# A change to a kernel

A Trainium2 kernel in Tile for eight cores. Each change is traced through the code before it is run; then its result is given, and at the end why.

## The inputs

From the reference program:

~~~python
D_MODEL = 2048
BATCH = 1
SEQ = 256
DEPTH = 1
DIFF_HEADS = 8
DIFF_QK_DIM = 64
DIFF_V_DIM = 2 * DIFF_QK_DIM
DIFF_DIM = DIFF_HEADS * DIFF_V_DIM
Q_BLOCK = 128
RWKV_HEADS = 16
RWKV_HEAD_DIM = 64
RWKV_DIM = RWKV_HEADS * RWKV_HEAD_DIM
DECAY_LORA = 64
AAA_LORA = 64
GATE_LORA = 160
RWKV_IN = 3 * RWKV_DIM + 2 * DECAY_LORA + 2 * AAA_LORA + GATE_LORA
N_MEM = 256
MEM_HEADS = 4
MEM_HEAD_DIM = 256
MEM_DIM = MEM_HEADS * MEM_HEAD_DIM
N_BRANCH = 3
BRANCH_DIM = 1024
D_FF = 5632
CONV_WIDTH = 3
N_IN = 3 * DIFF_DIM + RWKV_IN + MEM_DIM + N_BRANCH * D_MODEL
NORM_EPS = 1e-6
LNX_EPS = 64e-5
kernel_name = "hybrid_diffattn_rwkv7_memxattn_convglu_encoder"
_first_inputs = setup_float32
_narrow_inputs = setup_float32
~~~

## The kernel

This version passes the check below. Parts that the changes do not touch are left out, as marked.

~~~python
import numpy as np
import ml_dtypes
from concourse import mybir, bass
BF = mybir.dt.bfloat16
F32 = mybir.dt.float32
AF = mybir.ActivationFunctionType
OP = mybir.AluOpType
AX = mybir.AxisListType
ALL8 = ("core_a", "core_b", "hbm")
GROUPS = [list(range(8))]
DECAY = float(np.exp(-0.5))
def input_shard_spec():
# ... lines 13 to 29 left out
def _consts():
# ... lines 31 to 47 left out
    b32 = j // 32 == t // 32
# ... lines 49 to 60 left out
def kernel(tc, ins, outs):
    nc = tc.nc
    out = outs[0]
    pid_s = nc.sync.partition_id()
    pid_g = nc.gpsimd.partition_id()
# ... lines 66 to 68 left out
    slope_d = nc.inline_tensor(
# ... lines 70 to 74 left out
    with es:
        wp = es.enter_context(tc.sbuf_pool(name="wp", bufs=1))
        kp = es.enter_context(tc.sbuf_pool(name="kp", bufs=1))
# ... lines 78 to 80 left out
        def w8(shape, name, dt=BF):
            return wp.tile(shape, dt, tag="w8", bufs=9, name=name)
        def T(shape, name, dt=BF):
            return kp.tile(shape, dt, name=name)
        def E1(shape, name, dt=BF):
            return kp.tile(shape, dt, tag="e1", bufs=7, name=name)
        def E2(shape, name, dt=BF):
            return kp.tile(shape, dt, tag="e2", bufs=6, name=name)
        def scr(shape, name, dt=F32, bufs=4):
            return kp.tile(shape, dt, tag="scr", bufs=bufs, name=name)
        def t8(nm):
            return kp.tile([128, 8, 64], BF, tag="t1", bufs=17, name=nm)
        def ps(tag, shape, name, dt=F32):
            return pp.tile(shape, dt, tag=tag, bufs={"pj": 2, "at": 2, "rw": 4}[tag], name=name)
# ... lines 95 to 98 left out
        def wdma(o, i):
            ins_ = nc.sync.dma_start(out=o, in_=i)
            if len(hist) >= 3:
                tc.add_manual_dep(
                    ins_.ins,
                    hist[-3].ins.name,
# ... lines 105 to 113 left out
        V, S, G, TE = nc.vector, nc.scalar, nc.gpsimd, nc.tensor
        act = S.activation
        S.preload_act_table_set("natural_log_exp_and_others")
        cb = T([128, cb_np.shape[1]], "cb")
        def C(n, lo=0, hi=None):
            o, w = coff[n]
            return cb[:, o + lo : o + (w if hi is None else hi)]
        x0 = ins["x"][0]
        m0 = ins["mem"][0]
        win = ins["w_in"][0].rearrange("(k p) n -> p k n", p=128)
        wkv = ins["w_mem_kv"][0].rearrange("(k p) n -> p k n", p=128)
        wup = ins["w_ffn_up"][0].rearrange("(k p) n -> p k n", p=128)
# ... lines 126 to 129 left out
        nc.sync.dma_start(out=cb[:, 0:128], in_=cb_d[:, 0:128])
        rg = T([16, 128], "rg")
        nc.sync.dma_start(out=rg[:], in_=ins["attn_norm_g"][0].rearrange("(k p) -> k p", p=128))
        for q in range(4):
            for i in range(2):
                (nc.scalar if i == 0 else nc.sync).dma_start(
                    out=xt[i][:, 512 * q : 512 * q + 512], in_=x0[128 * i : 128 * i + 128, 512 * q : 512 * q + 512]
                )
        wl = w4([128, 16, 64], "w_lora")
        wdma(wl[:], win[:, :, bass.ds(lora_off(pid_s) + 6144, 64)])
        wr = {}
        def wload(nm, src, w=128):
            wr[nm] = (w4 if w == 128 else w8)([128, 16, w], "w_" + nm)
            wsplit(wr[nm], src)
        def wcol(c0):
            return win[:, :, bass.ds(pid_s * 128 + c0, 128)]
        wload("k", wcol(4096))
# ... lines 147 to 173 stand in the diff
        for a_ in range(2):
            G.dma_start(
                out=rA[4 * a_ : 4 * a_ + 1, 0:64],
                in_=mu[a_ : a_ + 1, bass.ds(lora_off(pid_g) + 3072, 64)],
            )
            G.dma_start(out=rA[4 * a_ + 1 : 4 * a_ + 4, :], in_=mur[a_, :, bass.ds(pid_g * 128, 128)])
        prow("kk", "A", [ins["rwkv_k_k"][:, :]])
# ... lines 181 to 187 stand in the diff
        G.dma_start(out=wls[:, 2:4, :], in_=ins["rwkv_a2"][0].rearrange("d r c -> r d c"))
        g2 = ins["rwkv_g2"][0]
        G.dma_start(out=wls[:, 4:6, :], in_=g2[0:128].rearrange("(s r) c -> r s c", r=64))
# ... lines 191 to 214 stand in the diff
        I32 = mybir.dt.int32
        def newton(ss, n, scale, eps, nm, tok=None):
            v = T([128, n], nm + "_v", F32)
            y_ = T([128, n], nm + "_y", F32)
            t_ = T([128, n], nm + "_t", F32)
            if tok is None:
                V.tensor_scalar(v[:], ss, scale, eps, op0=OP.mult, op1=OP.add if eps > 1e-20 else OP.max)
            else:
                V.scalar_tensor_tensor(v[:], ss, scale, tok[0], op0=OP.mult, op1=OP.mult)
                V.tensor_scalar(v[:], v[:], eps, None, op0=OP.add)
# ... lines 225 to 227 left out
            V.tensor_scalar(y_[:].bitcast(I32), y_[:].bitcast(I32), 0x5F3759E0, None, op0=OP.add)
            for _ in range(2):
                V.tensor_tensor(t_[:], y_[:], y_[:], op=OP.mult)
                V.scalar_tensor_tensor(t_[:], t_[:], -0.5, v[:], op0=OP.mult, op1=OP.mult)
                V.scalar_tensor_tensor(y_[:], t_[:], 1.5, y_[:], op0=OP.add, op1=OP.mult)
            if tok is not None:
                V.tensor_tensor(y_[:], y_[:], tok[1], op=OP.mult)
            return y_
        def rowsum(po_, sq, nh):
            o_, _ = coff["bones"]
            r_ = C("ones", 0, 1) if nh == 1 else cb[:, o_ : o_ + 128 : 64]
            TE.matmul(po_, sq, r_, start=True, stop=True)
        def bcast(po_, col):
            TE.matmul(po_, col.broadcast_to([128, 128]), identf[:], start=True, stop=True)
        def bcast_heads(po_, cols, nm):
            ex = T([128, 4, 64], nm + "_ex", F32)
            V.tensor_copy(ex[:], cols.unsqueeze(2).broadcast_to([128, 4, 64]))
# ... lines 245 to 249 left out
        def bc2(ap):
            return ap.unsqueeze(1).broadcast_to([128, 2, 256])
        def proj(po, w, c0, n, act_t):
            for kt in range(16):
                TE.matmul(po, w[:, kt, c0 : c0 + n], act_t[:, kt, :], start=kt == 0, stop=kt == 15)
        def send(cc, sem, dst, src, pat="R p f -> S p R f"):
            inc = cc.remote_dma_broadcast_einops(dst, src, remote_sem=sem, repeat=pat)
# ... lines 257 to 259 left out
        V.tensor_copy(identf[:], C("ident"))
# ... lines 261 to 264 left out
        prg = ps("at", [128, 16], "prg", BF)
        TE.transpose(prg[:], rg[:], cb[0:16, 0:16])
# ... lines 267 to 269 left out
        for q in range(2):
            for i in range(2):
                sq = scr([128, 1024], "xsq", BF)
                act(sq[:], xt[i][:, 1024 * q : 1024 * q + 1024], AF.Square, accum_out=xss[:, i, q : q + 1])
        xg = w8([128, 16, 256], "xg")
        xpt = []
        for kg in range(4):
            pt = ps("rw", [128, 4, 256], "xpt", BF)
            xpt.append(pt)
            for j in range(4):
                kt = 4 * kg + j
                for i in range(2):
                    TE.transpose(pt[:, j, 128 * i : 128 * i + 128], xt[i][:, 128 * kt : 128 * kt + 128], ident)
            V.tensor_tensor(
                xg[:, 4 * kg : 4 * kg + 4, :], pt[:],
                ga_f[:, 4 * kg : 4 * kg + 4].unsqueeze(2).broadcast_to([128, 4, 256]), op=OP.mult,
# ... lines 286 to 288 left out
        rs_x = T([128, 2], "rs_x", F32)
        act(xs2[:], xs2[:], AF.Ln, scale=1.0 / 2048, bias=cons[:])
        act(rs_x[:], xs2[:], AF.Exp, scale=-0.5)
        po = ps("pj", [128, 256], "po_l")
        proj(po[0:64, :], wl, 0, 64, xg)
        prA = ps("at", [128, 16], "prA", BF)
        TE.transpose(prA[:], rA[:], cb[0:16, 0:16])
        pbc = ps("at", [128, 256], "x_pbc")
        for i in range(2):
            bcast(pbc[:, 128 * i : 128 * i + 128], rs_x[:, i : i + 1])
# ... lines 299 to 308 stand in the diff
        V.tensor_scalar(muc[:], muc[:], -1.0, 1.0, op0=OP.mult, op1=OP.add)
        def mix(dst, po, n, m0_, m1_, c0_, bi):
            pb = pbuf[bi]
            V.tensor_tensor(pb[0:n, 1:257], po, rb_x[0:n, :], op=OP.mult)
            t_ = scr([128, 256], "mixt")
            act(t_[0:n], pb[0:n, 1:257], AF.Copy, scale=c0_)
            V.scalar_tensor_tensor(t_[0:n], pb[0:n, 0:256], m0_, t_[0:n], op0=OP.mult, op1=OP.add)
            V.scalar_tensor_tensor(dst, pb[0:n, 2:258], m1_, t_[0:n], op0=OP.mult, op1=OP.add)
        lmine = T([64, 256], "lmine")
        mix(lmine[:], po[0:64, :], 64, pfA[0:64, 0:1], pfA[0:64, 4:5], muc[0:64, 0:1], 0)
# ... lines 319 to 323 left out
        V.tensor_scalar(kah[:, 1:2], PF("ka"), -0.5, 1.0, op0=OP.mult, op1=OP.add)
# ... lines 325 to 327 left out
        V.tensor_tensor(rsx2[:], rs_x[:], rs_x[:], op=OP.mult)
        half = pid_v % 2
        rsq_x = T([128, 2], "rsq_x", F32)
        V.tensor_copy(rsq_x[:, 0:1], rs_x[:, bass.ds(half, 1)])
        V.tensor_copy(rsq_x[:, 1:2], rsx2[:, bass.ds(half, 1)])
        xq2 = w8([128, 2, 16, 128], "xq2")
        xq, xql = xq2[:, 0], xq2[:, 1]
        def xq_part(kg):
            V.tensor_copy(xq[:, 4 * kg : 4 * kg + 4, :], xg[:, 4 * kg : 4 * kg + 4, bass.ds(half * 128, 128)])
            for j in range(4):
                kt = 4 * kg + j
                V.scalar_tensor_tensor(
                    xql[:, kt, :], xpt[kg][:, j, bass.ds(half * 128, 128)], ga_f[:, kt : kt + 1], xq[:, kt, :],
                    op0=OP.mult, op1=OP.subtract,
                )
        rkv = {}
        def rproj(i, nm, mid=None):
            po = ps("pj", [128, 256], "po_" + nm)
            proj(po[:], wr[nm], 0, 128, xg)
            d_ = T([128, 256], "t_" + nm)
            mix(d_[:], po[:], 128, pfA[:, 1 + i : 2 + i], pfA[:, 5 + i : 6 + i], muc[:, 1 + i : 2 + i], (i + 1) % 2)
            rkv[nm] = d_
        rproj(1, "k")
        kT = rkv["k"]
        kkr = T([128, 256], "kkr")
        V.tensor_scalar(kkr[:], kT[:], PF("kk"), None, op0=OP.mult)
        ksq = scr([128, 256], "ksq", BF)
        act(ksq[:], kkr[:], AF.Square)
        rproj(0, "r")
        rT = rkv["r"]
# ... lines 358 to 367 stand in the diff
        def HP(f, pre=(), opens=False, done=None):
            H.append((f, pre, opens, done))
        def LC(*steps):
            L.append([list(steps), 0])
        def F(n=1):
            for _ in range(n):
                st_["it"] += 1
                if H:
                    f, pre, opens, done = H[0]
                    if all(p in tok for p in pre) and not (opens and st_["pj"] >= 2):
                        H.pop(0)
                        st_["pj"] += 1 if opens else 0
                        f()
                        if done:
                            tok.add(done)
                ran = 0
                for c in L:
                    if ran < 2 and c[0] and c[1] <= st_["it"]:
                        f, pre, done, wait = c[0][0]
                        if all(p in tok for p in pre):
                            c[0].pop(0)
                            f()
                            if done:
                                tok.add(done)
                            c[1] = st_["it"] + wait
                            ran += 1
        def left():
            return bool(H) or any(c[0] for c in L)
        def mm_pieces(name, shape, mms, step, pre=()):
            for a in range(0, len(mms), step):
                def run(a=a):
                    if a == 0:
                        st_[name] = ps("pj", shape, name)
                    for i in range(a, min(a + step, len(mms))):
                        o_, l_, r_, st, sp = mms[i]
                        TE.matmul(o_(st_[name]), l_, r_, start=st, stop=sp)
                HP(run, pre, a == 0, name if a + step >= len(mms) else None)
        def closes(f):
            def g():
                f()
                st_["pj"] -= 1
            return g
# ... lines 410 to 413 left out
        def mtr(kg):
            pt = ps("at", [128, 4, 256], "mpt", BF)
            for j in range(4):
                kt = 4 * kg + j
                for i in range(2):
                    TE.transpose(pt[:, j, 128 * i : 128 * i + 128], mt[i][:, 128 * kt : 128 * kt + 128], ident)
            raw = rawt[kg // 2][:, 4 * (kg % 2) : 4 * (kg % 2) + 4, :]
            act(raw, pt[:], AF.Copy)
        def mhi(kg):
            raw = rawt[kg // 2][:, 4 * (kg % 2) : 4 * (kg % 2) + 4, :]
            V.tensor_tensor(
                mg_[:, 4 * kg : 4 * kg + 4, :], raw,
                PF("gm", 4 * kg, 4).unsqueeze(2).broadcast_to([128, 4, 256]), op=OP.mult,
            )
            if kg < 2:
                for j in range(4):
                    kt = 4 * kg + j
                    lt = kp.tile([128, 256], F32, tag="lt", bufs=1, name="lt")
                    G.tensor_scalar(lt[:], raw[:, j, :], PF("gm", kt), None, op0=OP.mult)
                    G.tensor_tensor(lo[:, kt, :], lt[:], mg_[:, kt, :], op=OP.subtract)
        def mlo(kt):
# ... lines 435 to 444 stand in the diff
                w_ = w8([128, 16, 256], f"wg{n}")
                wsplit(w_, win[:, :, bass.ds(pid_s * 256 + 7584 + 2048 * n, 256)])
                wg.append(w_)
            for n in (0, 2, 1):
                wb[n] = w4([128, 8, 256], f"wb{n}")
                wdma(wb[n][:], ins["w_branch"][0, n].rearrange("(k p) n -> p k n", p=128))
            wo_l.append(w8([128, 16, 256], "wo"))
            wsplit(wo_l[0], ins["w_out"][0].rearrange("(k p) n -> p k n", p=128))
        og, mgt, box = [], [], {}
        def open1():
            og[:] = [w4([128, 8, 256], f"og{n}") for n in range(3)]
            mgt[:] = [w4([128, 8, 2, 128], f"mgt{i}") for i in range(2)]
            box["col1"] = tc.collective(
# ... lines 458 to 465 stand in the diff
        def k0():
            ms2 = T([128, 2], "ms2", F32)
            V.reduce_sum(ms2[:], mss[:], axis=AX.X)
            st_["rs_m"] = newton(ms2[:], 2, 1.0 / 2048, 1e-6, "rsm")
            r2 = T([128, 2], "rsm2", F32)
            V.tensor_tensor(r2[:], st_["rs_m"][:], st_["rs_m"][:], op=OP.mult)
            st_["rsm2"] = r2
        LC(*[(lambda q=q, i=i: msq(q, i), ("mtr3",), None, 2) for q in range(2) for i in range(2)], (k0, (), "k0", 2))
# ... lines 474 to 479 stand in the diff
        def d1():
            pqk = st_["pqk"]
            dsq = scr([128, 2, 256], "dsq", BF)
            act(dsq[:], pqk[:], AF.Square)
            for m in range(2):
                s = slice(64 * m, 64 * m + 64)
                act(dqz[s, m, :], pqk[s, 0, :], AF.Copy, scale=gq8[s])
# ... lines 487 to 491 left out
        def d2():
            pss = ps("at", [128, 4, 2], "pss")
            for a_ in range(2):
                for i in range(2):
                    rowsum(pss[:, 2 * a_ + i, :], st_["dsq"][:, a_, 128 * i : 128 * i + 128], 2)
            tk = T([128, 2, 8], "dtok", F32)
            for i, src in enumerate((rsx2, rs_x)):
                V.tensor_copy(
                    tk[:, i, :].rearrange("p (a i m) -> p a i m", a=2, i=2),
                    src[:].unsqueeze(1).unsqueeze(3).broadcast_to([128, 2, 2, 2]),
                )
            st_["drs"] = newton(pss[:].rearrange("p a b -> p (a b)"), 8, 1.0 / 64, 1e-6, "drs", (tk[:, 0, :], tk[:, 1, :]))
        def d3():
            pdk = ps("at", [128, 256], "pdk")
            bcast_heads(pdk, st_["drs"][:, 4:8], "drs")
            tk_ = scr([128, 256], "dktmp")
# ... lines 508 to 517 stand in the diff
            sq = scr([128, 2, 128], "mqsq", BF)
            act(sq[:], st_["pmq"][:], AF.Square)
            for fh in range(2):
                act(mqn[:, fh, :], st_["pmq"][:, fh, :], AF.Copy, scale=mqf[:, fh : fh + 1])
            st_["mqsq"] = sq
        def q2():
            pmr = ps("at", [128, 1], "pmr2")
            for fh in range(2):
# ... lines 526 to 539 stand in the diff
            for fh in range(2) for q in range(2) for kt in range(16)], 8, ("mlo",))
        def k1():
            sq = scr([128, 2, 256], "mksq", BF)
            act(sq[:], st_["pmk"][:], AF.Square)
            st_["mksq"] = sq
        def k2():
            pmr = ps("at", [128, 2], "pmr")
            for i in range(2):
                for fh in range(2):
                    TE.matmul(pmr[:, i : i + 1], st_["mksq"][:, fh, 128 * i : 128 * i + 128], C("ones", 0, 1), start=fh == 0, stop=fh == 1)
            st_["mrk"] = newton(pmr[:], 2, 1.0 / 256, 1e-6, "mrk", (st_["rsm2"][:], st_["rs_m"][:]))
            tk_ = scr([128, 2, 256], "mktmp")
            for fh in range(2):
                act(tk_[:, fh, :], st_["pmk"][:, fh, :], AF.Copy, scale=mqf[:, 2 + fh : 3 + fh])
            st_["mkt"] = tk_
        def k3():
            pmb = ps("at", [128, 256], "pmb")
# ... lines 557 to 559 left out
        LC((k1, ("pmk", "k0"), None, 1), (k2, (), None, 3), (closes(k3), (), "mk", 2))
        mm_pieces("pmv", [128, 2, 256], [
            ((lambda po, i=i: po[:, i, :]), mg_[:, kt, 128 * i : 128 * i + 128], wr["mv"][:, kt, :], kt == 0, kt == 15)
            for i in range(2) for kt in range(16)], 8)
        mv = T([128, 2, 256], "mv")
        def mv1():
            for i in range(2):
                act(mv[:, i, :], st_["pmv"][:, i, :], AF.Copy, scale=st_["rs_m"][:, i : i + 1])
        LC((closes(mv1), ("pmv", "k0"), "mv", 1))
        sd = C("dist").rearrange("p (a b) -> p a b", a=2)
        nlam = T([128, 1], "nlam", F32)
        def lamf():
            lpr = T([128, 2, 64], "lpr", F32)
            l4 = lamt[:].rearrange("p (a b c) -> p a b c", a=2, b=2)
# ... lines 574 to 578 left out
            V.tensor_scalar(nlam[:], nlam[:], -0.2, None, op0=OP.add)
            V.tensor_scalar(C("dist"), C("dist"), slope[:], None, op0=OP.mult)
        LC((lamf, ("mhi0",), "lam", 1))
        aT = E1([128, 2, 256], "aT")
        def da1(qt):
            p_ = ps("at", [128, 2, 256], "pss2")
# ... lines 585 to 587 left out
        def da2(qt):
            sb = scr([128, 2, 256], "dsb")
            drs = st_["drs"]
            for m in range(2):
                V.scalar_tensor_tensor(
                    sb[:, m, :], st_["pss2"][:, m, :], drs[:, 2 * qt + m : 2 * qt + m + 1], sd[:, qt, :], op0=OP.mult, op1=OP.add
# ... lines 594 to 597 left out
            e_ = scr([128, 2, 256], "de")
# ... lines 599 to 601 left out
        def da3(qt):
            e_, mx = st_["de"], st_["dmx"]
# ... lines 604 to 610 left out
            pT = ps("at", [128, 2, 128], "paT", BF)
# ... lines 612 to 615 left out
            pod = ps("at", [128, 256], "pod")
# ... lines 617 to 624 left out
            pos = ps("at", [128, 2], "pos")
# ... lines 626 to 630 left out
            ors = ps("at", [128, 256], "ors")
# ... lines 632 to 637 left out
        def ma1():
            p_ = ps("at", [128, 256], "pms2")
# ... lines 640 to 644 left out
            e_ = scr([128, 256], "me")
            act(e_[:], p_[:], AF.Exp, scale=st_["mrq"][:], bias=mx[:, 0:1], accum_out=mx[:, 1:2])
            st_["me"], st_["mmx"] = e_, mx
        def ma2():
            mx = st_["mmx"]
            V.reciprocal(mx[:, 2:3], mx[:, 1:2])
            pr_ = kp.tile([128, 256], BF, tag="ap", bufs=2, name="mpr")
            V.tensor_scalar(pr_[:], st_["me"][:], mx[:, 2:3], None, op0=OP.mult)
            st_["mpr"] = pr_
        def ma3():
            pT = ps("at", [128, 2, 128], "pmT", BF)
# ... lines 656 to 658 left out
            act(mT[:], pT[:], AF.Copy)
            st_["mT"] = mT
        def ma4():
            pom = ps("at", [128, 2, 128], "pom")
# ... lines 663 to 666 left out
            act(o_mm[:], pom[:].rearrange("p a b -> p (a b)"), AF.Copy)
            send(box["c1"], box["c1"].sems[2], og[2][:], o_mm[:])
        LC((ma1, ("mk", "mq"), None, 3), (ma2, (), None, 2), (ma3, (), None, 1), (ma4, ("mv", "open1"), "og2", 8))
        tgt = T([128, 3, 2, 256], "tgt")
        def gate_e(n, j):
            z_ = scr([128, 256], "zg")
            V.tensor_tensor(z_[:], st_[f"pg{n}{j}"][:], rb_x[:], op=OP.mult)
            act(tgt[:, n, j, :], z_[:], AF.Tanh, scale=0.5)
        for n in (0, 2, 1):
            for j in range(2):
                for a in range(2):
                    def run(n=n, j=j, a=a):
                        if a == 0:
                            st_[f"pg{n}{j}"] = ps("pj", [128, 256], "pgate")
                        for kt in range(8 * a, 8 * a + 8):
                            TE.matmul(st_[f"pg{n}{j}"][:], wg[n][:, kt, 128 * j : 128 * j + 128], xg[:, kt, :], start=kt == 0, stop=kt == 15)
                    HP(run, (), a == 0, f"pg{n}{j}" if a else None)
                LC((closes(lambda n=n, j=j: gate_e(n, j)), (f"pg{n}{j}",), f"tg{n}{j}", 1))
        msum = E2([128, 2, 256], "msum", F32)
        def branch(n, j, first):
# ... lines 687 to 692 left out
                TE.matmul(pb2[:], wb[n][:, k_, 128 * j : 128 * j + 128], r_, start=k_ == 0, stop=k_ == 7)
            if first:
                V.scalar_tensor_tensor(msum[:, j, :], tgt[:, n, j, :], 1.0, pb2[:], op0=OP.add, op1=OP.mult)
            else:
                t_ = scr([128, 256], "gt")
                V.scalar_tensor_tensor(t_[:], tgt[:, n, j, :], 1.0, pb2[:], op0=OP.add, op1=OP.mult)
                V.tensor_tensor(msum[:, j, :], msum[:, j, :], t_[:], op=OP.add)
        for n in (0, 2):
# ... lines 701 to 714 stand in the diff
        ta = E1([128, 2, 256], "ta")
        pz = ps("at", [128, 2, 256], "pz")
        pa = ps("at", [128, 2, 256], "pa")
        for d in range(2):
            TE.matmul(pz[:, d, :], wls[:, d, :], tw[:, d, :], start=True, stop=True)
        for d in range(2):
            TE.matmul(pa[:, d, :], wls[:, 2 + d, :], gl[:, 2 + d, :], start=True, stop=True)
        for d in range(2):
# ... lines 723 to 734 stand in the diff
        V.tensor_scalar(th1[:, 0, :], th1[:, 0, :], 1.0, None, op0=OP.add)
        V.tensor_tensor_scan(Lc[:, 0, :], scn[:, 0:256], th1[:, 0, :], 0.0, op0=OP.mult, op1=OP.add)
        V.tensor_scalar(th1[:, 1, :], th1[:, 1, :], 1.0, None, op0=OP.add)
        V.tensor_tensor_scan(
            Lc[:, 1, :][:, ::-1], scn[:, 256:512][:, ::-1], th1[:, 1, :][:, ::-1], 0.0, op0=OP.mult, op1=OP.add
        )
        Pi = E1([128, 2, 256], "Pi")
        iP = E1([128, 2, 256], "iP")
        F(1)
        tg = T([64, 3, 256], "tg")
        act(iP[:], Lc[:], AF.Exp, scale=DECAY / 2)
        act(Pi[:], Lc[:], AF.Exp, scale=-DECAY / 2)
        kdir = E1([128, 2, 256], "kdir")
        V.tensor_scalar(kdir[:], ta[:], kah[:, 0:1], kah[:, 1:2], op0=OP.mult, op1=OP.add)
# ... lines 749 to 757 stand in the diff
        BE, KA = t8("BE"), t8("KA")
        V.tensor_tensor(fl2(BE), fl2(ta), fl2(iP), op=OP.mult)
        AR = E2([128, 8, 2, 64], "AR")
# ... lines 761 to 767 stand in the diff
            V.tensor_tensor(
                a_[:, :, hi_ if d == 0 else lo_], pv_[:, :, lo_ if d == 0 else hi_], kk4[:, :, hi_ if d == 0 else lo_], op=OP.mult
            )
            V.tensor_tensor(AR[:, 4 * d : 4 * d + 4, 1, :], pv_, rT[:].rearrange("p (n t) -> p n t", t=64), op=OP.mult)
        V.tensor_tensor(fl2(KA), fl2(kdir), fl2(iP), op=OP.mult)
        act(tg[:], gl[:, 4:7, :], AF.Tanh, scale=0.5)
        V.tensor_scalar(tg[:], tg[:], 0.5, 0.5, op0=OP.mult, op1=OP.add)
# ... lines 775 to 786 left out
        def tr64(dst, src, plist=range(8)):
            for p in plist:
                for h in range(2):
                    s = slice(64 * h, 64 * h + 64)
                    TE.transpose(dst(p)[s], src(p)[s], cb[s, coff["ident"][0] + 64 * h : coff["ident"][0] + 64 * h + 64])
        def b8(n):
            return C(n).unsqueeze(1).broadcast_to([128, 8, 64])
        mg = C("mg")
        ma = C("ma")
        NM = E2([128, 8, 128], "NM")
        KM = E2([128, 8, 128], "KM")
        def gram(L_, dst, d):
            pg = ps("rw", [128, 4, 128], "pg")
            smm(lambda p: pg[:, p - 4 * d, :], lambda p: L_[:, p, :],
                lambda p: AR[:, p, :, :].rearrange("q a b -> q (a b)"), plist=range(4 * d, 4 * d + 4))
            V.tensor_tensor(
                dst[:, 4 * d : 4 * d + 4, :], pg[:],
                mg[:, 128 * d : 128 * d + 128].unsqueeze(1).broadcast_to([128, 4, 128]), op=OP.mult,
            )
        An = t8("An")
        pA = ps("rw", [128, 8, 64], "pA")
        smm(lambda p: pA[:, p, :], lambda p: AR[:, p, 0, :], lambda p: BE[:, p, :])
        for d in range(2):
            V.tensor_tensor(
                An[:, 4 * d : 4 * d + 4, :], pA[:, 4 * d : 4 * d + 4, :],
                ma[:, 64 * d : 64 * d + 64].unsqueeze(1).broadcast_to([128, 4, 64]), op=OP.mult,
            )
        gram(BE, NM, 0)
        gram(BE, NM, 1)
        F(1)
        N_ = NM[:, :, 0:64]
        N0, A0, L1, L1T, L2T = t8("N0"), t8("A0"), t8("L1"), t8("L1T"), t8("L2T")
# ... lines 819 to 827 stand in the diff
            pn = ps("rw", [128, 8, 64], "pn")
            smm(lambda p: pn[:, p, :], lambda p: ac_[:, p, :], lambda p: nc_[:, p, :])
            N2, A2 = t8(f"N2_{lv}"), t8(f"A2_{lv}")
            V.tensor_copy(N2[:], pn[:])
            pa_ = ps("rw", [128, 8, 64], "pa_")
            smm(lambda p: pa_[:, p, :], lambda p: nc_[:, p, :], lambda p: ac_[:, p, :])
# ... lines 834 to 839 stand in the diff
        tokB, tokK = t8("tokB"), t8("tokK")
        tokV = T([128, 4, 64], "tokV")
        def toks1():
            pt1 = ps("rw", [128, 2, 8, 64], "pt1", BF)
            tr64(lambda p: pt1[:, 0, p, :], lambda p: AR[:, p, 0, :])
            tr64(lambda p: pt1[:, 1, p, :], lambda p: BE[:, p, :])
            act(tokA[:, :, 0, :], pt1[:, 0], AF.Copy)
            act(tokB[:], pt1[:, 1], AF.Copy)
        def toks2():
            pt2 = ps("rw", [128, 12, 64], "pt2", BF)
            tr64(lambda p: pt2[:, p, :], lambda p: KA[:, p, :])
            tr64(lambda p: pt2[:, 8 + p, :], lambda p: vT[:, 64 * p : 64 * p + 64], plist=range(4))
            act(tokV[:], pt2[:, 8:12, :], AF.Copy)
            act(tokK[:], pt2[:, 0:8, :], AF.Copy)
        def toks3():
            pmv = ps("rw", [128, 8, 64], "pmv")
            smm(lambda p: pmv[:, p, :], lambda p: KM[:, p, 0:64], lambda p: tokV[:, p % 4, :])
            act(tokA[:, :, 1, :], pmv[:], AF.Copy)
        side = [toks1, toks2, toks3]
        for lv in range(3):
# ... lines 860 to 862 left out
            V.tensor_tensor(TXn[:], ptx[:], TX[:], op=OP.add)
# ... lines 864 to 868 left out
            V.tensor_tensor(Xn[:], px[:], X[:], op=OP.add)
# ... lines 870 to 873 left out
            F(2)
        py = ps("rw", [128, 8, 64], "py")
        smm(lambda p: py[:, p, :], lambda p: L1T[:, p, :], lambda p: X[:, p, :])
        pyt = ps("rw", [128, 8, 64], "pyt")
        smm(lambda p: pyt[:, p, :], lambda p: L1[:, p, :], lambda p: TX[:, p, :])
        Y1, Y1t = t8("Y1"), t8("Y1t")
        V.tensor_copy(Y1[:], py[:])
        act(Y1t[:], pyt[:], AF.Copy)
        F(2)
# ... lines 883 to 890 left out
        F(2)
        py2 = ps("rw", [128, 8, 64], "py2")
        smm(lambda p: py2[:, p, :], lambda p: L2T[:, p, :], lambda p: X[:, p, :])
        Y2 = t8("Y2")
        V.tensor_copy(Y2[:], py2[:])
        F(2)
# ... lines 897 to 910 left out
        F(2)
# ... lines 912 to 914 left out
        V.tensor_tensor(XM[:], pX[:], b8("i64"), op=OP.add)
# ... lines 916 to 919 left out
        V.tensor_tensor(Psi[:], pS[:], PC[:].unsqueeze(2).broadcast_to([128, 8, 64]), op=OP.mult)
# ... lines 921 to 926 left out
        def hop(st):
            pst = ps("rw", [128, 2, 64], "pst")
            for d, (p, nx) in enumerate(((st + 1, st + 2), (6 - st, 5 - st))):
                smm(lambda p_: pst[:, d, :], lambda p_: XM[:, p, :], lambda p_: ST[:, p, :], plist=(p,))
                V.scalar_tensor_tensor(
                    ST[:, nx, :], pst[:, d, :], PC[:, p : p + 1], Psi[:, p, :], op0=OP.mult, op1=OP.add
                )
        pY = ps("rw", [128, 4, 64], "pY")
        for h in range(2):
            s = slice(64 * h, 64 * h + 64)
            TE.matmul(pY[s].rearrange("p a b -> p (a b)"), zer[s], kkn[s], start=True, stop=False)
        hop(0)
        V.tensor_tensor(RT_[:], prt[:], AR[:, :, 1, :], op=OP.add)
# ... lines 940 to 953 left out
        F(1)
# ... lines 955 to 958 left out
        rkp = scr([128, 256], "rkp", BF)
        V.scalar_tensor_tensor(rkp[:], rT[:], PF("rk"), kT[:], op0=OP.mult, op1=OP.mult)
        pm = ps("rw", [128, 256], "pm")
        TE.matmul(pm[:], C("cent"), yb[:], start=True, stop=True)
        ysq = scr([128, 256], "ysq", BF)
        act(ysq[:], pm[:], AF.Square)
        pb_ = ps("rw", [128, 256], "pb_")
        TE.matmul(pb_[:], C("bones"), rkp[:], start=True, stop=True)
# ... lines 967 to 984 stand in the diff
        V.tensor_tensor(yc[:], yc[:], bon[:], op=OP.add)
        o_rw = T([128, 256], "o_rw")
        V.tensor_tensor(o_rw[:], yc[:], gg[:], op=OP.mult)
        send(box["c1"], box["c1"].sems[1], og[1][:], o_rw[:])
        while left():
            F(1)
        c1, col1 = box["c1"], box["col1"]
        mbh = T([128, 2, 2, 128], "mbh")
        for th in range(2):
# ... lines 994 to 998 left out
            t_ = scr([128, 2, 128], "gt1")
            V.scalar_tensor_tensor(t_[:], tgt[:, 1, :, sl], 1.0, pb2[:], op0=OP.add, op1=OP.mult)
            V.tensor_tensor(mbh[:, th], msum[:, :, sl], t_[:], op=OP.add)
            send(c1, c1.sems[3 + th], mgt[th][:].rearrange("p r a t -> p r (a t)"), mbh[:, th].rearrange("p a t -> p (a t)"))
        col1.__exit__(None, None, None)
        FT = [(0, 128), (128, 128), (256, 128), (384, 128), (512, 128), (640, 64)]
# ... lines 1005 to 1012 left out
        for q in range(6):
            nk = 3 if q < 5 else 1
            w_ = (w8 if q < 5 else w4)([128, nk, 2, 640], f"wu{q}")
            for a_ in range(2):
                wdma(w_[:, :, a_, :], wup[:, 3 * q : 3 * q + nk, bass.ds(pid_s * 704 + 5632 * a_, 640)])
            wu.append(w_)
        wrem = w4([128, 16, 2, 64], "wrem")
        for a_ in range(2):
            wdma(wrem[:, :, a_, :], wup[:, :, bass.ds(pid_s * 704 + 5632 * a_ + 640, 64)])
        wd = []
        dview = ins["w_ffn_down"][0].rearrange("(r f) n -> f r n", r=8)
        for (f0, n_) in FT:
            w_ = w4([128, 8, 256], "wd")
            wdma(w_[0:n_], dview[f0 : f0 + n_])
            wd.append(w_)
        x2 = E1([128, 2, 256], "x2")
        x2s = E1([128, 2, 256], "x2s")
        h2h = T([128, 2, 2, 128], "h2h")
        pssq = ps("rw", [128, 2], "pssq")
        for th in range(2):
            sl = slice(128 * th, 128 * th + 128)
            pw = ps("at", [128, 2, 128], "pwo")
            for j in range(2):
                TE.matmul(pw[:, j, :], xres[:, th, 128 * j : 128 * j + 128], C("ident2"), start=True, stop=False)
                for kt in range(16):
                    TE.matmul(pw[:, j, :], wo_l[0][:, kt, 128 * j : 128 * j + 128], mgt[th][:, kt // 2, kt % 2, :], start=False, stop=kt == 15)
            act(h2h[:, th, 0, :], pw[:, 0, :], AF.Copy, scale=gfh[:, 0:1])
# ... lines 1040 to 1050 left out
        for q in range(3):
            w_ = w8([128, 2, 8, 256], f"ag{q}")
            ag += [w_[:, 0], w_[:, 1]]
        ofg = [w4([128, 8, 256], f"ofg{i}") for i in range(2)]
        col3 = tc.collective(
            replica_groups=GROUPS,
            shared_outs=[ag[i][0:n_] for i, (f0, n_) in enumerate(FT)] + [o[:] for o in ofg], sems=8,
# ... lines 1058 to 1069 left out
        def up_mm(i, th=None):
            f0, n_ = FT[i]
# ... lines 1072 to 1081 left out
        def up_ev(i):
            f0, n_ = FT[i]
# ... lines 1084 to 1097 left out
            send(c3, c3.sems[i], ag[i][0:n_], ac[0:n_])
# ... lines 1099 to 1108 left out
        def down(i, t_):
            n_ = FT[i][1]
            for r_ in range(8):
                TE.matmul(pd[t_][:], ag[i][0:n_, r_, 128 * t_ : 128 * t_ + 128], wd[i][0:n_, r_, :], start=False, stop=i == 5 and r_ == 7)
        for t_ in range(2):
# ... lines 1114 to 1120 left out
        for t_ in range(2):
# ... lines 1122 to 1126 left out
            send(c3, c3.sems[6 + t_], ofg[t_][:], ofin[:, t_, :])
# ... lines 1128 to 1131 left out
~~~

## The check

Each version is built for the chip and then run in the instruction-level simulator with its race detector on. The run must end, and the outputs must be finite and agree with the reference within bounds. A version can fail by a data race, a semaphore race, a deadlock, NaN or inf, wrong values, a read of memory that it has not written, or a refusal by the build. The simulator fills memory that was never written with NaN and refuses most reads of bytes that still belong to an earlier tile. Tile gives a tile its slot at its first write; tiles of one tag take their slots in the order in which the code first writes them, while other ready work may be reordered; a deadlock over slots is found when the kernel is built.

## Change 1, to the kernel above

~~~diff
--- before.py
+++ after.py
@@ -147,27 +147,28 @@
         wload("r", wcol(3072))
         wload("v", wcol(5120))
         wdma(cb[:, 128:], cb_d[:, 128:])
+        wload("dq", wcol(0))
+        wload("dk", wcol(1024))
         mt = [w4([128, 2048], f"mt{i}") for i in range(2)]
         for i in range(2):
             wdma(mt[i][:], m0[128 * i : 128 * i + 128, :])
-        wload("dq", wcol(0))
-        wload("dk", wcol(1024))
         hd = pid_s // 2
+        wload("dv", wcol(2048))
         wload("mq", win[:, :, bass.ds(hd * 256 + 6560, 256)], 256)
-        wload("dv", wcol(2048))
         wload("mk", wkv[:, :, bass.ds(hd * 256, 256)], 256)
         wload("mv", wkv[:, :, bass.ds(hd * 256 + 1024, 256)], 256)
         rA = T([16, 128], "rA")
-        rB = T([80, 128], "rB")
+        rB = T([32, 128], "rB")
+        rC = T([32, 128], "rC")
         pcol = {}
         G.memset(rA[:], 0.0)
-        cnt = {"A": 8, "B": 0}
-        def prow(name, grp, srcs):
-            t_ = rA if grp == "A" else rB
+        cnt = {"A": 8, "B": 0, "C": 0}
+        def prow(name, grp, srcs, eng=None):
+            t_ = {"A": rA, "B": rB, "C": rC}[grp]
             pcol[name] = (grp, cnt[grp])
             for src in srcs:
                 n_, w_ = src.shape
-                G.dma_start(out=t_[cnt[grp] : cnt[grp] + n_, 0:w_], in_=src)
+                (eng or G).dma_start(out=t_[cnt[grp] : cnt[grp] + n_, 0:w_], in_=src)
                 cnt[grp] += n_
         mu = ins["rwkv_mu"][0]
         mur = mu[:, 0:3072].rearrange("a (j q) -> a j q", j=3)
@@ -181,7 +182,6 @@
         prow("ka", "A", [ins["rwkv_k_a"][:, :]])
         prow("w0", "A", [ins["rwkv_w0"][0]])
         prow("a0", "A", [ins["rwkv_a0"][0]])
-        G.memset(rB[:], 0.0)
         wls = T([64, 7, 128], "wls")
         G.memset(wls[0:32, 6, :], 0.0)
         G.dma_start(out=wls[:, 0:2, :], in_=ins["rwkv_w2"][0].rearrange("d r c -> r d c"))
@@ -191,24 +191,28 @@
         G.dma_start(out=wls[32:64, 6, :], in_=g2[128:160])
         zer = T([128, 64], "zer")
         G.memset(zer[:], 0.0)
-        prow("gm", "B", [ins["mem_norm_g"][0].rearrange("(k p) -> k p", p=128)])
-        prow("mqk", "B", [ins["mem_qk_g"][0].rearrange("a (j p) -> (a j) p", p=128)])
-        prow("dqk", "B", [ins["diff_qk_g"][0].rearrange("a m d -> a (m d)")])
-        prow("sub", "B", [ins["diff_subln_g"][:, :]])
-        prow("rk", "B", [ins["rwkv_r_k"][0].rearrange("h d -> (h d)").unsqueeze(0)])
-        prow("lg", "B", [ins["rwkv_lnx_g"][:, :]])
-        prow("lb", "B", [ins["rwkv_lnx_b"][:, :]])
+        G.memset(rC[:], 0.0)
+        prow("gm", "B", [ins["mem_norm_g"][0].rearrange("(k p) -> k p", p=128)], S)
+        prow("mqk", "B", [ins["mem_qk_g"][0].rearrange("a (j p) -> (a j) p", p=128)], S)
+        prow("dqk", "B", [ins["diff_qk_g"][0].rearrange("a m d -> a (m d)")], S)
+        prow("sub", "B", [ins["diff_subln_g"][:, :]], S)
+        prow("rk", "B", [ins["rwkv_r_k"][0].rearrange("h d -> (h d)").unsqueeze(0)], S)
+        prow("lg", "B", [ins["rwkv_lnx_g"][:, :]], S)
+        prow("lb", "B", [ins["rwkv_lnx_b"][:, :]], S)
+        nB = cnt["B"]
         slope = T([128, 1], "slope", F32)
-        G.dma_start(out=slope[:], in_=slope_d[bass.ds(pid_g, 1), :].rearrange("a p -> p a"))
         lamt = T([128, 256], "lamt")
-        G.dma_start(out=lamt[:], in_=ins["diff_lambda"].rearrange("a b c -> a (b c)").broadcast_to([128, 256]))
-        prow("gf", "B", [ins["ffn_norm_g"][0].rearrange("(k p) -> k p", p=128)[bass.ds(pid_g * 2, 2), :]])
         cw, cbias = ins["ffn_conv_w"][0], ins["ffn_conv_b"][0]
-        for a_ in range(4):
-            v_ = cw[a_] if a_ < 3 else cbias
-            prow(f"c{a_}", "B", [v_[0:640].rearrange("(r p) -> r p", p=128), v_[640:704].unsqueeze(0)])
         xres = T([128, 2, 256], "xres")
-        G.dma_start(out=xres[:], in_=x0[:, bass.ds(pid_g * 256, 256)].rearrange("(t p) d -> p t d", p=128))
+        def late_params():
+            nc.sync.dma_start(out=slope[:], in_=slope_d[bass.ds(pid_s, 1), :].rearrange("a p -> p a"))
+            nc.sync.dma_start(out=lamt[:], in_=ins["diff_lambda"].rearrange("a b c -> a (b c)").broadcast_to([128, 256]))
+            prow("gf", "C", [ins["ffn_norm_g"][0].rearrange("(k p) -> k p", p=128)[bass.ds(pid_s * 2, 2), :]], nc.sync)
+            nc.sync.dma_start(out=xres[:], in_=x0[:, bass.ds(pid_s * 256, 256)].rearrange("(t p) d -> p t d", p=128))
+            for a_ in range(4):
+                v_ = cw[a_] if a_ < 3 else cbias
+                prow(f"c{a_}", "C", [v_[0:640].rearrange("(r p) -> r p", p=128), v_[640:704].unsqueeze(0)], nc.sync)
+        late_params()
         identf = T([128, 128], "identf", F32)
         cons = T([128, 1], "cons", F32)
         ident = C("ident")
@@ -299,10 +303,11 @@
         rb_x = T([128, 256], "rb_x", F32)
         pfA = T([128, 16], "pfA", F32)
         V.tensor_copy(pfA[:], prA[:])
-        pfB = T([128, 80], "pfB", F32)
+        pfB = T([128, 32], "pfB", F32)
+        pfC = T([128, 32], "pfC", F32)
         def PF(n, i=0, w=1):
             grp, o = pcol[n]
-            return (pfA if grp == "A" else pfB)[:, o + i : o + i + w]
+            return {"A": pfA, "B": pfB, "C": pfC}[grp][:, o + i : o + i + w]
         V.tensor_copy(rb_x[:], pbc[:])
         muc = T([128, 4], "muc", F32)
         V.tensor_tensor(muc[:], pfA[:, 0:4], pfA[:, 4:8], op=OP.add)
@@ -358,10 +363,15 @@
         pk = ps("at", [128, 2, 2], "pk")
         for i in range(2):
             rowsum(pk[:, i, :], ksq[:, 128 * i : 128 * i + 128], 2)
-        xq_part(0)
         krs = newton(pk[:].rearrange("p a b -> p (a b)"), 4, 1.0, 1e-24, "krs")
         pkb = ps("at", [128, 256], "pkb")
         bcast_heads(pkb, krs[:], "krs")
+        rproj(2, "v")
+        vT = rkv["v"]
+        kkn = T([128, 256], "kkn")
+        V.tensor_tensor(kkn[:], kkr[:], pkb[:], op=OP.mult)
+        for kg in range(4):
+            xq_part(kg)
         H, L = [], []
         tok = set()
         st_ = {"pj": 0, "it": 0}
@@ -435,10 +445,6 @@
             V.scalar_tensor_tensor(
                 lo[:, kt, :], rawt[kt // 8][:, kt % 8, :], PF("gm", kt), mg_[:, kt, :], op0=OP.mult, op1=OP.subtract
             )
-        for kg in range(4):
-            HP(lambda kg=kg: mtr(kg), done=f"mtr{kg}")
-        LC(*[(lambda kg=kg: mhi(kg), (f"mtr{kg}",), f"mhi{kg}", 1) for kg in range(4)],
-           *[(lambda kt=kt: mlo(kt), (), "mlo" if kt == 15 else None, 1) for kt in range(8, 16)])
         wg, wb, wo_l = [], {}, []
         def late_loads():
             for n in range(3):
@@ -458,8 +464,6 @@
                 replica_groups=GROUPS, shared_outs=[og[0][:], og[1][:], og[2][:], mgt[0][:], mgt[1][:]], sems=5
             )
             box["c1"] = box["col1"].__enter__()
-        HP(late_loads)
-        HP(open1, done="open1")
         def msq(q, i):
             sq = scr([128, 1024], "msq", BF)
             act(sq[:], mt[i][:, 1024 * q : 1024 * q + 1024], AF.Square, accum_out=mss[:, i, q : q + 1])
@@ -474,6 +478,11 @@
         mm_pieces("pqk", [128, 2, 256], [
             ((lambda po, a_=a_: po[:, a_, :]), wr[nm][:, kt, :], xg[:, kt, :], kt == 0, kt == 15)
             for a_, nm in enumerate(("dq", "dk")) for kt in range(16)], 8)
+        LC((lambda: late_loads(), ("mtr2",), None, 1))
+        for kg in range(4):
+            HP(lambda kg=kg: mtr(kg), done=f"mtr{kg}")
+        LC(*[(lambda kg=kg: mhi(kg), (f"mtr{kg}",), f"mhi{kg}", 1) for kg in range(4)],
+           *[(lambda kt=kt: mlo(kt), (), "mlo" if kt == 15 else None, 1) for kt in range(8, 16)])
         dqf = T([128, 3, 256], "dqf", F32)
         dqz, dkn = dqf[:, 0:2, :], dqf[:, 2, :]
         G.memset(dqz, 0.0)
@@ -508,10 +517,19 @@
             act(tk_[:], st_["pqk"][:, 1, :], AF.Copy, scale=PF("dqk", 1))
             V.tensor_tensor(dkn, tk_[:], pdk[:], op=OP.mult)
         LC((d1, ("pqk",), None, 1), (d2, (), None, 3), (closes(d3), (), "dqk", 2))
+        mm_pieces("pvv", [128, 2, 128], [
+            ((lambda po, i=i: po[:, i, :]), xg[:, kt, 128 * i : 128 * i + 128], wr["dv"][:, kt, :], kt == 0, kt == 15)
+            for i in range(2) for kt in range(16)], 16)
+        dv = T([128, 2, 128], "dv")
+        def dv1():
+            for i in range(2):
+                act(dv[:, i, :], st_["pvv"][:, i, :], AF.Copy, scale=rs_x[:, i : i + 1])
+        LC((closes(dv1), ("pvv",), "dv", 1))
         mm_pieces("pmq", [128, 2, 128], [
             ((lambda po, fh=fh: po[:, fh, :]), wr["mq"][:, kt, 128 * fh : 128 * fh + 128], (xq, xql)[q][:, kt, :],
              q == 0 and kt == 0, q == 1 and kt == 15)
             for fh in range(2) for q in range(2) for kt in range(16)], 16, ("xq",))
+        HP(open1, pre=("mlo",), done="open1")
         mqk = T([128, 3, 256], "mqk", F32)
         mkn, mqn = mqk[:, 0:2, :], mqk[:, 2, :].rearrange("p (a b) -> p a b", a=2)
         def q1():
@@ -526,14 +544,6 @@
                 TE.matmul(pmr[:], st_["mqsq"][:, fh, :], C("ones", 0, 1), start=fh == 0, stop=fh == 1)
             st_["mrq"] = newton(pmr[:], 1, 1.0 / 256, 1e-6, "mrq", (rsq_x[:, 1:2], rsq_x[:, 0:1]))
         LC((closes(q1), ("pmq",), None, 1), (q2, (), "mq", 3))
-        mm_pieces("pvv", [128, 2, 128], [
-            ((lambda po, i=i: po[:, i, :]), xg[:, kt, 128 * i : 128 * i + 128], wr["dv"][:, kt, :], kt == 0, kt == 15)
-            for i in range(2) for kt in range(16)], 16)
-        dv = T([128, 2, 128], "dv")
-        def dv1():
-            for i in range(2):
-                act(dv[:, i, :], st_["pvv"][:, i, :], AF.Copy, scale=rs_x[:, i : i + 1])
-        LC((closes(dv1), ("pvv",), "dv", 1))
         mm_pieces("pmk", [128, 2, 256], [
             ((lambda po, fh=fh: po[:, fh, :]), wr["mk"][:, kt, 128 * fh : 128 * fh + 128], (mg_, lo)[q][:, kt, :],
              q == 0 and kt == 0, q == 1 and kt == 15)
@@ -701,14 +711,22 @@
             for j in range(2):
                 HP(lambda n=n, j=j: branch(n, j, n == 0), (f"og{n}", f"tg{n}{j}"))
         def prb():
-            prB = ps("at", [128, 80], "prB", BF)
-            TE.transpose(prB[:], rB[:], cb[0:80, 0:80])
-            V.tensor_copy(pfB[:], prB[:])
+            prB = ps("at", [128, 32], "prB", BF)
+            TE.transpose(prB[:, 0:nB], rB[0:nB, :], cb[0:nB, 0:nB])
+            V.tensor_copy(pfB[:, 0:nB], prB[:, 0:nB])
             V.tensor_scalar(gq8[:], PF("dqk"), 0.125, None, op0=OP.mult)
             V.tensor_scalar(sub8[:], PF("sub"), 0.8, None, op0=OP.mult)
             V.tensor_scalar(mqf[:, 0:2], PF("mqk", 0, 2), 1.0 / 16, None, op0=OP.mult)
             V.tensor_copy(mqf[:, 2:4], PF("mqk", 2, 2))
+        def prc():
+            prC = ps("at", [128, 32], "prC", BF)
+            TE.transpose(prC[:], rC[:], cb[0:32, 0:32])
+            V.tensor_copy(pfC[:], prC[:])
             V.tensor_scalar(gfh[:], PF("gf", 0, 2), 0.5, None, op0=OP.mult)
+        LC((prc, ("mq",), None, 1))
+        prb()
+        tok.add("xq")
+        F(4)
         tw = T([64, 2, 256], "tw")
         act(tw[:], gl[:, 0:2, :], AF.Tanh)
         th1 = E2([128, 2, 256], "th1", F32)
@@ -723,12 +741,6 @@
             act(th1[:, d, :], pz[:, d, :], AF.Tanh, scale=0.5, bias=w0h[:, d : d + 1])
         for d in range(2):
             act(ta[:, d, :], pa[:, d, :], AF.Tanh, scale=0.5, bias=w0h[:, 2 + d : 3 + d])
-        kkn = T([128, 256], "kkn")
-        V.tensor_tensor(kkn[:], kkr[:], pkb[:], op=OP.mult)
-        xq_part(1)
-        rproj(2, "v")
-        vT = rkv["v"]
-        prb()
         F(1)
         Lc = E2([128, 2, 256], "Lc", F32)
         scn = C("scan")
@@ -749,9 +761,6 @@
         V.tensor_tensor(kdir[:], kdir[:], bc2(kT[:]), op=OP.mult)
         V.tensor_scalar(ta[:], ta[:], 0.5, 0.5, op0=OP.mult, op1=OP.add)
         V.tensor_tensor(ta[:], ta[:], bc2(kkn[:]), op=OP.mult)
-        xq_part(2)
-        xq_part(3)
-        tok.add("xq")
         F(1)
         def fl2(t):
             return t[:].rearrange("p a b -> p (a b)")
@@ -761,7 +770,7 @@
         kk4 = kkn[:].rearrange("p (n t) -> p n t", t=64)
         for d in range(2):
             e_ = slice(0, 1) if d == 0 else slice(63, 64)
-            G.tensor_copy(AR[:, 4 * d : 4 * d + 4, 0, e_], kk4[:, :, e_])
+            act(AR[:, 4 * d : 4 * d + 4, 0, e_], kk4[:, :, e_], AF.Copy)
         for d in range(2):
             a_, pv_ = AR[:, 4 * d : 4 * d + 4, 0, :], Pi[:, d, :].rearrange("p (n t) -> p n t", t=64)
             lo_, hi_ = slice(0, 63), slice(1, 64)
@@ -819,9 +828,6 @@
         X, TX = t8("X0"), t8("TX0")
         V.tensor_tensor(A0[:], An[:], b8("b16"), op=OP.mult)
         V.tensor_tensor(N0[:], N_, b8("b16"), op=OP.mult)
-        G.tensor_tensor(L1T[:], An[:], b8("b32"), op=OP.mult)
-        G.tensor_tensor(L2T[:], An[:], b8("b64"), op=OP.mult)
-        G.tensor_tensor(L1[:], N_, b8("b32"), op=OP.mult)
         V.tensor_tensor(X[:], b8("i64"), N0[:], op=OP.subtract)
         V.tensor_tensor(TX[:], b8("i64"), A0[:], op=OP.subtract)
         def square(nc_, ac_, lv):
@@ -834,6 +840,9 @@
             act(A2[:], pa_[:], AF.Copy)
             return N2, A2
         Nc, Ac = square(N0, A0, 0)
+        V.tensor_tensor(L1T[:], An[:], b8("b32"), op=OP.mult)
+        V.tensor_tensor(L1[:], N_, b8("b32"), op=OP.mult)
+        V.tensor_tensor(L2T[:], An[:], b8("b64"), op=OP.mult)
         gram(KA, KM, 0)
         gram(KA, KM, 1)
         tokA = E2([128, 8, 2, 64], "tokA")
@@ -967,18 +976,18 @@
         pv = ps("rw", [128, 2, 2], "pv")
         for i in range(2):
             rowsum(pv[:, i, :], ysq[:, 128 * i : 128 * i + 128], 2)
-        yc = scr([128, 256], "yc")
+        yc = E1([128, 256], "yc", F32)
         act(yc[:], pm[:], AF.Copy, scale=PF("lg"))
         yr = newton(pv[:].rearrange("p a b -> p (a b)"), 4, 1.0 / 64, 64e-5, "yr")
         pgg = ps("rw", [128, 256], "pgg")
         for i in range(3):
             TE.matmul(pgg[:], wls[:, 4 + i, :], tg[:, i, :], start=i == 0, stop=i == 2)
-        gg = scr([128, 256], "gg")
+        gg = E1([128, 256], "gg", F32)
         act(gg[:], pgg[:], AF.Copy)
         F(1)
         yrs = ps("rw", [128, 256], "yrs")
         bcast_heads(yrs, yr[:], "yr")
-        bon = scr([128, 256], "bon")
+        bon = E1([128, 256], "bon", F32)
         V.tensor_tensor(bon[:], pb_[:], vT[:], op=OP.mult)
         V.tensor_scalar(bon[:], bon[:], PF("lb"), None, op0=OP.add)
         V.tensor_tensor(yc[:], yc[:], yrs[:], op=OP.mult)
~~~

### Trace

1. Hunks in order.
 - Loads: `dq`, `dk` move ahead of `mt`; `dv` moves ahead of `mq`.
 - `rB` shrinks to [32,128], `rC` is new, and `prow` gains an engine.
 - The `rB` memset goes and an `rC` memset comes.
 - The B rows are loaded from `S`. Slope, lambda, `gf`, `xres` and conv rows are loaded from `nc.sync` with `pid_s`.
 - `pfB` shrinks to 32 columns, `pfC` is new, and `PF` picks by group.
 - `rproj(2, "v")`, `kkn` and all `xq_part` calls move ahead of the queue definitions.
 - `mtr` moves behind `pqk`, `late_loads` becomes a chain, `pvv` precedes `pmq`, and `open1` follows `pmq` with pre `mlo`.
 - `prb` runs early and is followed by `tok.add("xq")` and `F(4)`; `prc` is new.
 - The AR edge copy goes to `act`; L1T, L1, L2T go to `V`, after `square`.
 - `yc`, `gg`, `bon` go from tag scr to e1.

2. Row counts. Group B: `gm` 16 (2048/128), `mqk` 4 (2 by 256), `dqk` 2, `sub` 1, `rk` 1, `lg` 1, `lb` 1, so `nB` = 26. Group C: `gf` 2 plus 4 × (5+1) = 24, also 26. Both fit 32.

3. Without the memset, are unwritten `rB` bytes read? `TE.transpose(prB[:, 0:nB], rB[0:nB, :], cb[0:nB, 0:nB])` reads rows 0 to 25, all 128 columns. The rows must be full width: `gm` and `mqk` split by p=128; `dqk` is 2×64, used as `gq8[s]` over both halves; `sub` is DIFF_V_DIM = 128; `rk`, `lg`, `lb` serve 128 channels as scalars in `PF("rk")`, `PF("lg")`, `PF("lb")`. The exact input shapes stand in left-out lines, but these uses need 128. Rows 26 to 31 are never touched. The conv remainder rows are 64 wide, and they are in `rC`, covered by `G.memset(rC[:], 0.0)`.

4. A 2-byte PE transpose writes pairs, and the Trainium skill's page on PSUM says an odd count clobbers the following half-word. Here 26 and 32 are even, each a unit-step run from the tile start. `pfB[:, 0:nB]` copies exactly what was written, and `PF` never reaches column 26.

5. Do the new DMA issuers cast? The skill's DMA page ties dtype casts to GpSimd. `xres` takes `x0`, which SP and ACT already load to bf16 `xt`; `gf` resembles `attn_norm_g`, already loaded by sync into bf16 `rg`. `slope` is F32, and the dtype of `slope_d` is in left-out lines, as are those of lambda and conv. Nothing printed shows a mismatch. Indices use `pid_s` on sync, the matching register. `late_params` is called right after its definition, so every destination is written before its consumer.

6. Ordering of `rC`: the memset on Pool, then DMAs from sync into the same tile. Tile tracks these writes, so the WAW edge is generated.

7. Moved names. `prb` reads `rB` and writes `pfB` and the small factor tiles before `F(4)`, ahead of any `mhi`, `d1` or `q1`. `kkn` needs `pkb`, written just above by `bcast_heads`. The mixing buffer for v is (2+1)%2 = 1, as before. `xq_part(0..3)` reads all four `xpt` tiles, which hold the four "rw" slots; the next printed "rw" tile is `pA`, much later, so earlier release only loosens this. "at" holds `pk` then `pkb`; `kkn` frees `pkb` before `prB`, `pz`, `pa`.

8. Does the queue run, and does `open1` execute before `send(box["c1"], box["c1"].sems[1], ...)`, which is plain code? H is now pqk 4 pieces, mtr 4, pvv 2, pmq 4, open1, pmk 8 and so on. Iterations 1 to 4 (`F(4)`) run pqk, pj = 1, and `d1` runs at 4. Iteration 5: `mtr0`, then `mhi0` and `d2`. Iteration 7: `mtr2`, then `late_loads`. Iteration 8: `mtr3`, with msq and `mhi3` taking both chain places. Iteration 9: pvv opens (pj 2), `mlo(8)`, `d3` closes (pj 1). Iteration 11: pmq opens, `dv1` closes. Iteration 14: pmq done. The mhi/mlo chain has 12 steps with wait 1, iterations 5 to 16, and only two chains stand before it, never both ready together. So `mlo` is set at 16 and `open1` runs at 17.

9. Counting printed F trips before the send: 4, then 1+1+1+1 to 8, three levels of 2 to 14, then four F(2) to 22, then 1 and 1 to 24. So 17 comes before the send. `ma4` waits on "open1" itself. The diff branch's send stands in left-out lines; `lamf` finds a free place about iteration 13 and `da1` only about 17 with several steps behind it, so `box` is filled by then regardless.

10. Can `while left()` spin for ever? `open1` needs `mlo`, which depends only on mtr pieces ahead of it in H. pmk needs `mlo` and pj < 2; `q1` closed pmq at 15. `prc` needs "mq", set by `q2` about 17. No token is produced behind its own consumer in H. `gfh` and the conv columns are read after the loop, where `prc` has run.

11. Slots in w8. Before the late loads: three w tiles, `xg`, `xq2`, and `mg_`, `lo`, `rawt` if those are w8 too (declarations left out), at most 9. `mhi0` writes `mg_` and `lo` at iteration 5, `mtr2` writes `rawt[1]` at 7, and `late_loads` follows in that same trip, so wg0 comes after them all. The late loads then wait for `mq`, `mk`, `mv`, the raws, `lo`, whose readers need nothing later on the sync queue. No cycle. In w4, `open1` now comes after `dq`, `dk`, `mt`, `dv` have their last readers traced, looser than before.

12. Tag t1: `square` now writes N2_0 and A2_0 before L1T, L1, L2T. The set of live tiles after that point is the same: BE, KA, An, N0, A0, X, TX, two squares and three L tiles make 12 of 17. `py` reads L1T far later.

13. Tag e1: a [128,256] F32 tile is 1024 bytes, equal to [128,2,256] bf16. By then `ta`, `Pi`, `iP`, `kdir` had their printed readers; `yc`, `gg`, `bon` plus `aT` make 4 of 7, with left-out users unseen. In scr, only `rkp` and `ysq` remain from this stretch and both are read before the `F(1)` after `gg`, which relieves the four slots.

14. Operands. `act(AR[..., e_], kk4[:, :, e_], AF.Copy)` is [128,4,1] both sides, SBUF on ACT, legal. The L products on `V` have two SBUF inputs, both starting at partition 0, so the quadrant warning does not apply. Space: `rB`+`rC` are 512 bytes per partition against 256, `pfB`+`pfC` 256 against 320, a growth of 192 bytes.

15. Weighing. No fault follows from the printed lines. The riskiest new access is the send through `box["c1"]` after `open1` moved behind `mlo`; the printed F trips close it at 17 against 24. The unmemset `rB` is closed by `rB[0:nB, :]`. Residual doubt lies in unseen dtypes of the moved DMAs and unseen slot users. The forecast is a pass.

Verdict before the run: it passes the check (chance of passing: 80 in 100).

### Result

The version passed the check.

## Why change 1 passed

A near version deadlocked:

~~~text
concourse.bass_interp.DeadlockException: Deadlock detected!
Tile lt_579 (needed by I-580, InstTensorScalarPtr from kernel.py::442) is waiting for a slot of tag 'lt' (without tag= or offset=, a tile's tag is its name) of pool 'kp' (bufs=1); all of that tag's slots are held by lt_576.
Tile mg_441 (needed by I-575, InstTensorTensor from kernel.py::434) is waiting for a slot of tag 'w8' of pool 'wp' (bufs=9); all of that tag's slots are held by w_mk_156, w_mq_153, w_mv_159, wg0_518, wg1_521, wg2_524, wo_533, xg_230, xq2_325.
If the tiles on a line above must be live at the same time, raise bufs= for their tag or give some of them another tag.
[cut]
~~~

From that version to this one:

~~~diff
--- before.py
+++ after.py
@@ -479,5 +479,5 @@
             ((lambda po, a_=a_: po[:, a_, :]), wr[nm][:, kt, :], xg[:, kt, :], kt == 0, kt == 15)
             for a_, nm in enumerate(("dq", "dk")) for kt in range(16)], 8)
-        HP(late_loads)
+        LC((lambda: late_loads(), ("mtr2",), None, 1))
         for kg in range(4):
             HP(lambda kg=kg: mtr(kg), done=f"mtr{kg}")
@@ -977,5 +977,5 @@
         for i in range(2):
             rowsum(pv[:, i, :], ysq[:, 128 * i : 128 * i + 128], 2)
-        yc = scr([128, 256], "yc")
+        yc = E1([128, 256], "yc", F32)
         act(yc[:], pm[:], AF.Copy, scale=PF("lg"))
         yr = newton(pv[:].rearrange("p a b -> p (a b)"), 4, 1.0 / 64, 64e-5, "yr")
@@ -983,10 +983,10 @@
         for i in range(3):
             TE.matmul(pgg[:], wls[:, 4 + i, :], tg[:, i, :], start=i == 0, stop=i == 2)
-        gg = scr([128, 256], "gg")
+        gg = E1([128, 256], "gg", F32)
         act(gg[:], pgg[:], AF.Copy)
         F(1)
         yrs = ps("rw", [128, 256], "yrs")
         bcast_heads(yrs, yr[:], "yr")
-        bon = scr([128, 256], "bon")
+        bon = E1([128, 256], "bon", F32)
         V.tensor_tensor(bon[:], pb_[:], vT[:], op=OP.mult)
         V.tensor_scalar(bon[:], bon[:], PF("lb"), None, op0=OP.add)
~~~

The easiest place to break was the order of first writes in tag `w8` (bufs=9). Change 1 puts `pqk` ahead of `mtr` and makes the late loads a chain step: `LC((lambda: late_loads(), ("mtr2",), None, 1))`. By hand, `pqk` takes trips 1 to 4. `mhi0` first writes `mg_` and `lo` in trip 5, `mtr2` runs in trip 7, and only then does `late_loads` write `wg` and `wo`. So `mg_` gets its slot first.

The near version had `HP(late_loads)` before the `mtr` pieces. Its message lists the nine holders: `w_mk`, `w_mq`, `w_mv`, `xg`, `xq2`, three `wg` and `wo`. `mg_441` finds none free. `w_mk` waits for `pmk`, which reads `mg_`. The gate matmuls that free `wg` are queued after that. The message also lists `w_mq` and `xq2` as held; their printed reader `pmq` does not read `mg_`, and the printed lines do not show why it had not freed them. `lt_576` is likely held because its subtract reads `mg_`, which blocks `lt_579`.

The rule comes from the description of the check and the message: a slot is taken at the first write, in code order within a tag. The run isolates neither of the two edits; that the `yc`, `gg`, `bon` move to `e1` plays no part in this message is likely.

On a chip. No chip run of this version is shown, and a pass in the simulator leaves that open.

The trace in hindsight. The forecast was right. Step 11 decided it: `mhi0` at trip 5, `mtr2` and `late_loads` at 7 recount correctly, and the near message shows what the reverse order costs. One part is likely false: "the late loads then wait for `mq`, `mk`, `mv`, the raws, `lo`". `lt_576`, computed from a raw tile, already holds a slot, yet the nine `w8` holders include no raw, so `rawt[0]` is likely outside `w8`. That step guessed at left-out declarations; the tag of `lo` stays unprinted. Step 9 also misplaces `lamf`: in trip 6 `mhi1` is the only ready printed chain step ahead of it (`d3` may not run before trip 8), so `lamf` runs in trip 6, not about 13. The preconditions of `da1` are left out, so it could start before 17, and only the pass shows that the diff branch's send still comes after `open1`.

Recounts agree: `nB` 26, `open1` at trip 17 against 24 printed trips, 12 of 17 in t1, growth 192 bytes. The pass settles the unseen dtypes of step 5, the row widths of step 3 and the left-out slot users of step 13, for the checker.

To carry over. When bulk loads move in a kernel whose tiles share one tag, list the first writes in traced order and check that every tile needed to free the current holders gets its slot before the loads fill the tag.
